# A change to a kernel

A Trainium2 kernel in Tile. Each change is traced through the code before it is run; then its result is given, and at the end why.

## The inputs

From the reference program:

~~~python
D_MODEL = 1024
BATCH = 1
SEQ = 512
DEPTH = 1
CHUNK = 64
N_HEADS_A = 4
HEAD_DIM_A = 64
WIDTH_A = N_HEADS_A * 2 * HEAD_DIM_A
Q_BLOCK = 128
N_HEADS_B = 8
HEAD_DIM_B = 64
WIDTH_B = N_HEADS_B * HEAD_DIM_B
N_PREV_CHUNKS = 8
REL_CLIP = 128
IN_COLS = 3 * WIDTH_A + 3 * WIDTH_B + 2 * D_MODEL
N_EXPERTS = 32
TOP_K = 4
D_FF = 1024
SWIGLU_ALPHA = 1.702
SWIGLU_LIMIT = 7.0
EXPERT_BLOCK = 128
DEEPNORM_ALPHA = (2 * DEPTH) ** 0.25
DEEPNORM_BETA = (8 * DEPTH) ** -0.25
LN_EPS = 1e-5
HEAD_DIM = D_MODEL // 16
NSA_HEADS = 6
NSA_KV_GROUPS = 2
NSA_HPG = NSA_HEADS // NSA_KV_GROUPS
CMP_BLOCK = 32
CMP_STRIDE = 16
CMP_HIDDEN = 2 * HEAD_DIM
SLC_BLOCK = 64
SLC_TOPN = 16
WINDOW = 512
NSA_QBLOCK = 64
FORCE_BONUS = 1000.0
NEG_BIG = -1e30
LB_FLOOR = 1e-30
SB_HEADS = 4
SB_QBLOCK = 128
HG_HEADS = 6
HG_KDIM = HEAD_DIM
HG_VDIM = HEAD_DIM
HG_CHUNK = 64
NUM_BUCKETS = 32
MAX_DISTANCE = 128
D_NSA = NSA_HEADS * HEAD_DIM
D_KV = NSA_KV_GROUPS * HEAD_DIM
D_SB = SB_HEADS * HEAD_DIM
def setup_inputs(seed=0):
    out = dict(first_inputs(seed))
    for name, value in second_inputs(seed + 1).items():
        if name != "x":
            out[name + "_2"] = value
    return out
def setup_inputs(seed=0):
    import zlib
    import numpy as np
    out = dict(_drawn_inputs(seed))
    spreads = {}
    factors = {'b_gate': 8.0,
     'lambda_q1': 24.477,
     'lambda_k1': 3.869,
     'lambda_q2': 4.906,
     'lambda_k2': 6.718,
     'subln_w': 5.452,
     'rel_bias': 8.0,
     'w_branch_b': 3.459,
     'b_router': 8.0,
     'b_exp_in': 8.0,
     'b_exp_out': 8.0,
     'cmp_pos_2': 8.0,
     'w_ck1_2': 5.547,
     'w_ck2_2': 5.529,
     'hg_norm_w_2': 5.943,
     'rel_bias_2': 5.089,
     'ln_b_2': 2.667}
    for name, (base, spread) in spreads.items():
        noise = np.random.default_rng([zlib.crc32(name.encode()), seed]).standard_normal(out[name].shape)
        drawn = base * np.exp(spread * noise) if base else spread * noise
        out[name] = jnp.asarray(drawn.astype(out[name].dtype))
    for name, factor in factors.items():
        out[name] = (out[name] * factor).astype(out[name].dtype)
    return out
~~~

## The kernel

This version passes the check below. Parts that the changes do not touch are left out, as marked.

~~~python
from contextlib import ExitStack, contextmanager
import numpy as np
import concourse.bacc as bacc
import concourse.bass as bass
import concourse.mybir as mybir
import concourse.tile as tile
from concourse._compat import with_exitstack
from concourse.bass_utils import run_bass_kernel_spmd
F32 = mybir.dt.float32
FR = mybir.dt.float32r
BF = mybir.dt.bfloat16
I32 = mybir.dt.int32
U32 = mybir.dt.uint32
AF = mybir.ActivationFunctionType
OP = mybir.AluOpType
AX = mybir.AxisListType
NEG = -1.0e30
ALPHA = 2.0 ** 0.25
NS, NH = 17, 10
LL = 4, 3
CE = 24
LP = 1
SM = 4
XO = "g0123"
MA, ME, MP, MV = 8, 14, 24, 34
HO, HI = 6, 3
W2 = 25
L2 = 1, 1
WC = 3
PV = (0,)
QT = "S"
MB = 0
SE = 12
PG = ()
FI = -1
RP = 1
HP = 50
F1, F2, F3 = "svpbqc", "h", "z"
WS, WN, WZ = 34, 78, 50
ZO = 3, 0, 1, 4, 2
FL, FS = 9, 3
RQ, LQ, S2 = 0, 0, 1
PO = ()
HK = ()
NL = "aAzZxyvw"
CH = "zZ"
# ... lines 47 to 53 stand in the diff
RL, RS = 3, 2
def mix_in(main, fill, nm, nf):
    i = j = 0
    for _ in main:
        i += 1
        while j * nm < i * nf:
            j += 1
            if next(fill, 1):
                break
    for _ in fill:
        pass
def weave(*gs):
    gs = [[0.0, 1.0 / n, g] for g, n in gs]
    while gs:
        x = min(gs, key=lambda x: x[0])
        x[0] += x[1]
        if next(x[2], 1):
            gs.remove(x)
        else:
            yield
class K:
    def __init__(self, tc, ctx, a, out, dbg):
        self.tc, self.nc, self.a, self.out, self.dbg = tc, tc.nc, a, out, dbg
        E = ctx.enter_context
        self.const = E(tc.tile_pool(name="const", bufs=1))
        self.S = E(tc.tile_pool(name="S", bufs=NS))
        self.W = E(tc.tile_pool(name="W", bufs=2))
        self.P = E(tc.tile_pool(name="P", bufs=2, space=bass.MemoryType.PSUM))
        self.D = E(tc.tile_pool(name="D", bufs=1, space=bass.MemoryType.DRAM))
        self.n = self.nsc = 0
        self.ws_init()
    def uid(self, s):
        self.n += 1
        return f"{s}_{self.n}"
    def slot(self, shape, dt=FR, name="s", tag=None):
        small = tag == "H" if tag else int(np.prod(shape[1:])) <= 1024
        return self.S.tile(shape, dt, name=self.uid(name), tag="H" if small else "S", bufs=NH if small else NS)
    def ps(self, shape, tag, bufs):
        return self.P.tile(shape, F32, name=self.uid(tag), tag=tag, bufs=bufs)
    def mm(self, shape=(128, 512)):
        return self.ps(list(shape), "mm", 4)
    def tp(self, shape=(128, 4, 128)):
        return self.ps(list(shape), "tp", 2)
    def sc(self, shape=(128, 512)):
        return self.ps(list(shape), "sc", 2)
    def scm(self):
        self.nsc += 1
        return self.mm() if SM and self.nsc % SM == 0 else self.sc()
    def w(self, shape, dt, tag, bufs=2):
        return self.W.tile(shape, dt, name=self.uid(tag), tag=tag, bufs=bufs)
    def mm3(self, out, l, r, start, stop, **kw):
        (lh, ll), (rh, rl) = l, r
        mm = self.nc.tensor.matmul
        mm(out, lh, rh, start=start, stop=False, **kw)
        mm(out, lh, rl, start=False, stop=False, **kw)
        return mm(out, ll, rh, start=False, stop=stop, **kw)
    def mm3s(self, ops, start, stop):
        for x, y in ((0, 0), (0, 1), (1, 0)):
            for out, l, r in ops:
                self.nc.tensor.matmul(out, l[x], r[y], start=start and x == y, stop=stop and x == 1)
    def split(self, src, hi, lo, scale=1.0, eng=None):
        nc = self.nc
        h = nc.scalar.activation(hi, src, AF.Copy, scale=scale)
        if scale == 1.0:
            l = (eng or nc.vector).tensor_tensor(lo, src, f(hi), op=OP.subtract)
        else:
            l = nc.vector.scalar_tensor_tensor(lo, src, scale, f(hi), op0=OP.mult, op1=OP.subtract)
        return h, l
    @contextmanager
    def behind(self, *ins):
        here = self.nc.cur_bb.bb.instructions
        with ExitStack() as st:
            for i in ins:
                if i is not None and any(x is i.ins for x in here):
                    st.enter_context(self.tc.issue_after(i.ins))
            yield
    def ws_init(self):
        self.plan, self.raws, self.ready = [], [], []
        self.ws_ld = self.ws_sp = self.ws_used = 0
        self.last_hi = self.last_lo = None
# ... lines 134 to 148 left out
    def ws_pump(self, nl, ns):
# ... lines 150 to 158 left out
        while self.ws_sp < min(ns, self.ws_ld):
# ... lines 160 to 167 left out
            self.last_hi, self.last_lo = self.split(raw, hi, lo, eng=self.nc.gpsimd if self.ws_sp - self.moe_at in PO else None)
# ... lines 169 to 202 left out
    def ln(self, x, g, b, out, kind, pool=1):
# ... lines 204 to 221 left out
        for i, sl in enumerate(sls):
            nc.scalar.activation(out[:, sl], x[:, sl], AF.Identity, scale=r[:, 1:2], bias=r[:, 2:3])
# ... lines 224 to 232 left out
    def block1(self):
# ... lines 234 to 331 left out
        def attn_a(u):
            qk, vt = units.pop(u), vts.pop(u)
            slope = 2.0 ** (-8.0 * (u + 1) / 4)
            bias = self.w([128, 512], F32, "bias", 3)
            nc.gpsimd.tensor_scalar(bias, self.dist, slope, None, op0=OP.mult)
            nc.gpsimd.memset(bias[0:64, 448:512], -NEG)
            o = self.mm()
            aT = self.slot([128, 4, 512], F32, "aT")
            vc = slice((u % 2) * 128, (u % 2) * 128 + 128)
            def finish(i, p0):
                self.pT(p0, i, aT[:, i, :])
                yield
                self.pv(o, i, lambda kt: vt[:, kt, vc], aT[:, i, :])
            last = None
            for i in range(4):
                kl = (i + 1) * 128
                (p0, s0), (p1, s1) = scores(qk, i, (bias, bias))
# ... lines 349 to 364 left out
            nc.scalar.activation(sq, ss, AF.Sqrt, scale=1.0 / 128, bias=self.eps)
# ... lines 366 to 369 left out
        def attn_b(j):
# ... lines 371 to 373 left out
            for s in range(2):
                hd = 2 * j + s
                bias = self.w([128, 512], F32, "bias", 3)
                nc.gpsimd.tensor_copy(bias[:, 0:256], nrb0[:, hd:hd + 1].to_broadcast([128, 256]))
                nc.scalar.dma_start(bias[:, 256:512], bass.AP(tensor=rbd.tensor, offset=rbd.offset + 384 * hd + 127,
                                                              ap=[[8 * 384 - 1, 128], [1, 256]]))
                nc.gpsimd.memset(bias[0:64, 448:512], -NEG)
                biases.append(bias)
            aTs = [self.slot([128, 4, 512], F32, "aT") for _ in range(2)]
# ... lines 383 to 406 left out
        def gate(n):
# ... lines 408 to 413 left out
            nc.scalar.activation(gts[jj][:, t, x, :], ps, AF.Tanh, scale=0.5, bias=hbg[:, j:j + 1])
# ... lines 415 to 508 left out
        self.look_l, self.look_s = OL, OS
# ... lines 510 to 513 left out
        h1d = self.D.tile([512, 1024], F32, name="h1d")
        self.h1d = h1d
        self.accd = self.D.tile([512, 1024], F32, name="accd")
        h1s, self.x0 = [], None
        self.oh0 = self.w([128, 4, 128], F32, "bias", 3)
        def sink(i, h1):
# ... lines 520 to 522 left out
            nc.scalar.dma_start(h1d[tk, :], h1)
# ... lines 524 to 526 left out
            if i == 3:
                with self.behind(self.last_mm):
# ... lines 529 to 604 left out
    def oh4(self, ixf):
        oh = self.w([128, 4, 32], F32, "oh4", 1)
        self.nc.vector.tensor_tensor(oh, self.iota32[:, None, :].to_broadcast([128, 4, 32]),
                                     ixf[:, :, None].to_broadcast([128, 4, 32]), op=OP.is_equal)
        return oh
# ... lines 610 to 617 left out
    def route(self, i):
# ... lines 619 to 626 left out
        ix = self.w([128, 8], U32, "ix")
        nc.vector.max_index(out=ix, in_max=mx, in_values=lg)
        ixf = self.ixf[:, i, :]
        nc.vector.tensor_copy(ixf, ix[:, 0:4])
        oh = self.oh4(ixf)
        sel = self.selb[:, i, :]
        with nc.allow_low_precision("ones and zeros"):
            nc.vector.tensor_reduce(out=sel, in_=oh.rearrange("p j e -> p e j"), axis=AX.X, op=OP.add)
# ... lines 635 to 650 left out
    def gates_of(self):
        nc, mx, ixf = self.nc, self.mx, self.ixf
        TT = nc.vector.tensor_tensor
        g4 = self.w([128, 4, 4], F32, "g4", 1)
        TT(g4, mx[:, :, 0:4], mx[:, :, 0:1].to_broadcast([128, 4, 4]), op=OP.subtract)
        nc.scalar.activation(g4, g4, AF.Exp)
        sm = self.w([128, 4], F32, "gsm", 1)
        nc.vector.tensor_reduce(out=sm, in_=g4, axis=AX.X, op=OP.add)
        nc.vector.reciprocal(sm, sm)
        TT(g4, g4, sm[:, :, None].to_broadcast([128, 4, 4]), op=OP.mult)
        p = self.w([128, 512], F32, "p", 4)
        oh = p.rearrange("p (i j e) -> p i j e", i=4, j=4)
        TT(oh, self.iota32[:, None, None, :].to_broadcast([128, 4, 4, 32]),
           ixf[:, :, :, None].to_broadcast([128, 4, 4, 32]), op=OP.is_equal)
        TT(oh, oh, g4[:, :, :, None].to_broadcast([128, 4, 4, 32]), op=OP.mult)
        nc.vector.tensor_reduce(out=self.G, in_=oh.rearrange("p i j e -> p i e j"), axis=AX.X, op=OP.add)
        self.split3(self.G, self.V[:, :, :, 2:5], p[:, 0:128].rearrange("p (i e) -> p i e", i=4))
# ... lines 668 to 685 left out
    def moe_xg(self):
        xg = self.slot([128, 2, 1024], F32, "xg")
        self.xg = [xg[:, i, :] for i in range(2)]
        for x in self.xg:
# ... lines 690 to 714 left out
    def ohT(self, e):
        nc, oh, tp = self.nc, self.onehot(e), self.tp()
        for i in range(4):
            nc.tensor.matmul(tp[:, i, :], oh[:, i, :], self.identb, start=True, stop=True)
# ... lines 719 to 721 left out
    def parts(self, e):
        return [self.V[:, i, e, :] for i in range(4)]
    def onehot(self, e, tag="oh"):
        oh = self.w([128, 4, 128], BF, tag, 3 if tag == "bias" else 1)
        self.last_oh = self.nc.vector.tensor_tensor(oh, self.iota1[:, None, :].to_broadcast([128, 4, 128]),
                                     self.posm[:, :, e:e + 1].to_broadcast([128, 4, 128]), op=OP.is_equal)
        return oh
    def index_mm(self, e, oh):
        ps = self.tp()
        for i in range(4):
            self.nc.tensor.matmul(ps[:, 0, :5], oh[:, i, :], self.V[:, i, e, :], start=i == 0, stop=i == 3)
        return ps
    def index_of(self, ps):
# ... lines 735 to 737 left out
        ix = self.w([128, 1], I32, "sx", 6)
        nc.vector.tensor_scalar(ix, sc[:, 1:2], self.pbig, None, op0=OP.add)
        return ix.bitcast(U32), sc[:, 4:5]
    def slots_of(self, oh, V):
        nc = self.nc
        ps = self.tp()
        for i in range(4):
            nc.tensor.matmul(ps[:, 0, :2], oh[:, i, :], V[i][:, 0:2], start=i == 0, stop=i == 3)
        ixf = self.w([128, 1], F32, "sxf")
        nc.vector.tensor_reduce(out=ixf, in_=ps[:, 0, 0:2], axis=AX.X, op=OP.add)
        ix = self.w([128, 1], I32, "sx", 6)
        nc.vector.tensor_scalar(ix, ixf, self.pbig, None, op0=OP.add)
        return ix.bitcast(U32)
    def gates_at(self, oh, V):
        nc = self.nc
        ps = self.tp()
        for i in range(4):
            nc.tensor.matmul(ps[:, 0, :3], oh[:, i, :], V[i][:, 2:5], start=i == 0, stop=i == 3)
# ... lines 756 to 758 left out
    def moe_gather(self, dst, src, ix):
        self.nc.gpsimd.indirect_dma_start(out=dst, out_offset=None, in_=src[:, :],
                                          in_offset=bass.IndirectOffsetOnAxis(ap=ix[:, 0:1], axis=0),
                                          bounds_check=511, oob_is_err=False)
        return dst
    def moe_sums(self, ix):
        y = self.slot([128, 1024], F32, "h4")
        return self.moe_gather(y, self.accd, ix)
    def t128(self, src, scale=1.0):
        xT = [self.slot([128, 8, 128], FR, "xT") for _ in range(2)]
        for _ in self.t128_in(xT, src, scale):
            pass
        return xT
    def t128_in(self, xT, src, scale=1.0, pairs=False):
        nc = self.nc
        for g in range(2):
            tp = self.tp()
            for k in range(4):
                c0 = k // 2 * 256 + k % 2
                nc.tensor.transpose(tp[:, k, :], src[g][:, c0:c0 + 255:2] if pairs else src[g][:, k * 128:(k + 1) * 128],
                                    self.ident)
            ks = slice(4 * g, 4 * g + 4)
            self.split(tp, xT[0][:, ks, :], xT[1][:, ks, :], scale)
            yield
    def moe_h(self, xT, ones, brow, get, hb=None, beside=None):
        nc = self.nc
        hb = hb or [self.mm() for _ in range(4)]
        for n in range(4):
            nc.tensor.matmul(hb[n], ones, brow[:, n * 512:(n + 1) * 512], start=True, stop=False)
        k = n = 0
        while k < 8:
            wh, wl = get()
            for c in range(0, wh.shape[1], 512):
                at = self.mm3(hb[n], (xT[0][:, k, :], xT[1][:, k, :]), (wh[:, c:c + 512], wl[:, c:c + 512]), False, k == 7)
                k, n = k + n // 3, (n + 1) % 4
                if beside and n == 0 and k < 8:
                    with self.tc.issue_after(at.ins):
                        next(beside, 0)
        for _ in beside or ():
            pass
        return hb
    def swiglu(self, hb):
        nc = self.nc
        r = []
        for n in range(2):
            t = self.w([128, 512], F32, "s", 2)
            u = self.w([128, 512], F32, "p", 4)
            with self.behind(self.last_hi):
                nc.scalar.activation(t, hb[n], AF.Tanh, scale=0.851)
                nc.scalar.activation(u, hb[2 + n], AF.Identity, bias=1.0)
            nc.vector.scalar_tensor_tensor(t, t, 1.0, hb[n], op0=OP.add, op1=OP.mult)
            nc.vector.tensor_scalar(u, u, 8.0, -6.0, op0=OP.min, op1=OP.max)
            nc.vector.scalar_tensor_tensor(u, t, GMAX, u, op0=OP.min, op1=OP.mult)
            r.append(u)
        return r
    def moe_y(self, aT, get, bank=None):
        yb = [(bank or self.sc)() for _ in range(2)]
        k = n = 0
        while k < 8:
            wh, wl = get()
            if len(wh.shape) == 3:
                wh, wl = (x.rearrange("p k c -> p (k c)") for x in (wh, wl))
            for c in range(0, wh.shape[1], 512):
                self.mm3(yb[n], (aT[0][:, k, :], aT[1][:, k, :]), (wh[:, c:c + 512], wl[:, c:c + 512]), k == 0, k == 7)
                k, n = k + n, 1 - n
        return yb
    def y_out(self, yb, y, ix, g):
        nc = self.nc
        with self.behind(self.last_lo):
            for n in range(2):
                ysl = y[:, n * 512:n * 512 + 512]
                nc.vector.scalar_tensor_tensor(ysl, yb[n], g, ysl, op0=OP.mult, op1=OP.add)
        nc.gpsimd.indirect_dma_start(out=self.accd[:, :], out_offset=bass.IndirectOffsetOnAxis(ap=ix[:, 0:1], axis=0),
                                     in_=y, in_offset=None, bounds_check=511, oob_is_err=False)
    def count(self):
        nc, c = self.nc, self.const
        pc = self.sc()
        for i in range(4):
            nc.tensor.matmul(pc[:, :32], self.onesb, self.selb[:, i, :], start=i == 0, stop=i == 3)
        self.xb = xb = c.tile([128, 32], F32, name="xb")
        nc.vector.tensor_scalar(xb, pc[:, :32], 128.0, None, op0=OP.is_gt)
        for n in (256.0, 384.0):
            nc.vector.scalar_tensor_tensor(xb, pc[:, :32], n, xb, op0=OP.is_gt, op1=OP.add)
        self.nx = c.tile([128, 2], F32, name="nx")
        nc.vector.tensor_reduce(out=self.nx[:, 0:1], in_=xb, axis=AX.X, op=OP.add)
# ... lines 844 to 853 stand in the diff
                cum, le, oe = t[:, 32:64], t[:, 64:96], t[:, 96:128]
                nc.vector.tensor_copy(jf, self.iota32[:, bass.ds(j, 1)])
                nc.vector.tensor_tensor_scan(cum, self.xb, self.iota32[:, 0:1].to_broadcast([128, 32]), 0.0, op0=OP.add, op1=OP.add)
                nc.vector.tensor_scalar(le, cum, jf, None, op0=OP.is_le)
                nc.vector.tensor_reduce(out=ef, in_=le, axis=AX.X, op=OP.add)
                nc.vector.tensor_tensor(le, le, self.xb, op=OP.mult)
                nc.vector.tensor_reduce(out=bf, in_=le, axis=AX.X, op=OP.add)
                nc.vector.tensor_tensor(bf, jf, bf, op=OP.subtract)
                nc.vector.tensor_scalar(bf, bf, 1.0, 128.0, op0=OP.add, op1=OP.mult)
                ei = self.w([128, 1], I32, "ovi", 1)
                nc.vector.tensor_copy(ei, ef)
                er = nc.sync.value_load(ei[0:1, 0:1], min_val=0, max_val=31)
                nc.vector.tensor_scalar(oe, self.iota32, ef, None, op0=OP.is_equal)
                pr = t[:, 128:256].rearrange("p (i e) -> p i e", i=4)
                pos = t[:, 4:8]
                oeb = oe[:, None, :].to_broadcast([128, 4, 32])
                nc.vector.tensor_tensor(pr, self.posm, oeb, op=OP.mult)
                nc.vector.tensor_reduce(out=pos, in_=pr, axis=AX.X, op=OP.add)
                nc.vector.tensor_scalar(pos, pos, bf, None, op0=OP.subtract)
                oh = self.w([128, 4, 128], BF, "oh", 1)
                nc.vector.tensor_tensor(oh, self.iota1[:, None, :].to_broadcast([128, 4, 128]),
                                        pos[:, :, None].to_broadcast([128, 4, 128]), op=OP.is_equal)
                V = self.w([128, 4, 5], BF, "ovV", 1)
                nc.vector.tensor_copy(V, self.V[:, :, 0, :])
                nc.vector.tensor_scalar(V[:, :, 0], pos, -1.0, self.pidx1, op0=OP.mult, op1=OP.add)
                nc.vector.tensor_tensor(pr, self.G, oeb, op=OP.mult)
                nc.vector.tensor_reduce(out=t[:, 12:16], in_=pr, axis=AX.X, op=OP.add)
# ... lines 881 to 887 stand in the diff
                e64 = self.w([64, 2], FR, "ove", 1)
                nc.vector.tensor_scalar(e64[:, 0:1], ecol[:64, :], ef[:64, :], None, op0=OP.is_equal)
                w1 = a["w_exp_in"][bass.ds(er, 1)].rearrange("o (k p) c -> p (o k) c", p=128)
                w2 = a["w_exp_out"][bass.ds(er, 1)].rearrange("o (k p) c -> p (o k) c", p=128)
                it = iter([w[:, k, c:c + 512] for w in (w1, w2) for k in range(8) for c in range(0, w.shape[2], 512)])
                def get():
                    raw, hi, lo = self.w([128, 512], F32, "bias", 3), self.w([128, 512], FR, "p", 4), self.w([128, 512], FR, "p", 4)
                    nc.sync.dma_start(raw, next(it))
                    self.split(raw, hi, lo)
                    return hi, lo
                hb = self.moe_h(xT, e64[:, 0:1].to_broadcast([64, 128]), self.bin[:64, :], get)
                aT = self.t128(self.swiglu(hb), 0.5)
                y = self.moe_sums(ix)
                self.y_out(self.moe_y(aT, get), y, ix, g)
    def moe(self):
        nc = self.nc
        self.look_l, self.look_s = LL
        self.ws_cap = self.moe_end
# ... lines 906 to 923 stand in the diff
            yb = self.moe_y(aT, self.ws_get)
            yt, g = self.slot([128, 2, 1024], FR, "yt"), gs.pop(e)
            for n in range(2):
                nsl = slice(512 * n, 512 * n + 512)
                self.split(yb[n], yt[:, 0, nsl], yt[:, 1, nsl], g)
            return yt
        def gates():
# ... lines 931 to 941 stand in the diff
                ix[2] = self.slots_of(ohs[2], self.parts(2))
                xg[2] = self.moe_gather(self.xg[0], self.h1d, ix[2])
                yield
                gates()
                yield
                yield
            elif r is not None:
                aT = [self.slot([128, 8, 128], FR, "xT") for _ in range(2)]
                yield from self.t128_in(aT, r, 0.5, True)
            if e < 31:
                x = xg.pop(e + 1)
                xT[e + 1] = [self.slot([128, 8, 128], FR, "xT") for _ in range(2)]
                yield from self.t128_in(xT[e + 1], [x[:, :512], x[:, 512:]])
            if 0 < e < 30:
                ps = self.index_mm(e + 2, oh)
                yield
                with self.behind(self.last_lo):
                    ix[e + 2], gs[e + 2] = self.index_of(ps)
                    xg[e + 2] = self.moe_gather(self.xg[e % 2], self.h1d, ix[e + 2])
            if e == 1:
                yield
# ... lines 963 to 979 stand in the diff
                self.look_s = LE
                self.acc_load()
                oT = [self.ohT(x) for x in (30, 31)]
                gT, b3 = self.out_bias()
            hb = self.moe_h(xT.pop(e), self.e64[:, e:e + 1].to_broadcast([128, 128]), self.bin, self.ws_get,
                            [x() for x in (self.sc, self.mm) * 2] if e == 1 else None, beside(e))
            r = self.swiglu(hb)
            if 0 < e < 31:
# ... lines 988 to 994 stand in the diff
                r = None
        self.ws_cap = self.moe_end + WC
        yt.append(y_parts(31))
        def last(i):
            ts = slice(128 * i, 128 * i + 128)
            for n in range(2):
                nsl = slice(512 * n, 512 * n + 512)
                ps = self.mm()
                nc.tensor.matmul(ps, gT[:, ts], b3[:, nsl], start=True, stop=False)
                for o, t in zip(oT, yt):
                    for x in range(2):
                        nc.tensor.matmul(ps, o[:, ts], t[:, x, nsl], start=False, stop=t is yt[1] and x == 1)
                av = self.acc[i // 2][:, i % 2, nsl]
                nc.vector.tensor_tensor(av, av, ps, op=OP.add)
        self.moe_last = last
    def softmax_exp(self, sc, kl, bias):
        nc = self.nc
        s = self.w([128, 512], F32, "s", 2)
        mn = self.w([128, 1], F32, "mn", 4)
        nc.vector.tensor_tensor_reduce(s[:, :kl], sc[:, :kl], bias, op0=OP.add, op1=OP.min, scale=1.0, scalar=3e38,
                                       accum_out=mn)
        p = self.w([128, 512], F32, "p", 4)
        sm = self.w([128, 1], F32, "sm", 6)
        nc.scalar.activation(p[:, :kl], s[:, :kl], AF.Exp, scale=-1.0, bias=mn, accum_out=sm)
        return p, sm
    def pT(self, p, i, aT):
        tp = self.tp()
        for kt in range(i + 1):
            self.nc.tensor.transpose(tp[:, kt, :], p[:, kt * 128:(kt + 1) * 128], self.ident)
        kl = 128 * i + 128
        self.nc.scalar.copy(aT[:, :kl], tp.rearrange("p k t -> p (k t)")[:, :kl])
    def pv(self, o, i, v, aT, start=True, stop=True):
        for kt in range(i + 1):
            self.nc.tensor.matmul(o[:, i * 128:(i + 1) * 128], v(kt), aT[:, kt * 128:(kt + 1) * 128],
                                  start=start and kt == 0, stop=stop and kt == i)
    def pv2(self, o, i, v, aT, start=True, stop=True):
        for kt in range(i + 1):
            for s in range(2):
                self.nc.tensor.matmul(o[64 * s:64 * s + 64, i * 128:(i + 1) * 128], v(s, kt), aT(s)[:, kt * 128:(kt + 1) * 128],
                                      start=start and kt == 0, stop=stop and kt == i)
    def block2_plan(self):
        w, a = self.a["w_in_2"], self.a
        c0 = 0
        for n in [512] + [128] * 10 + [256, 128, 18] + [128] * 7 + ["w_ck1_2", "w_cv1_2"] + [128] * 8:
            if isinstance(n, str):
                for x in range(2):
                    self.ws_add([128, 8, 128], (lambda r: r, a[n][1024 * x:1024 * x + 1024].rearrange("(k p) c -> p k c", p=128)),
                                joint=True)
            else:
                if n == 512:
                    self.ws_wide(w, c0)
                else:
                    self.ws_cols(w, c0, n)
                c0 += n
        for n in range(2):
            self.ws_wide(a["w_out_2"], n * 512)
    def block2_load(self):
        nc, c, a = self.nc, self.const, self.a
        cs = self.slot([128, 512], F32, "cst")
        nc.gpsimd.dma_start(cs, a["cst"][:, 0:512])
        lb = c.tile([128, 6, 3], F32, name="lb")
        nc.gpsimd.dma_start(lb[:, 0, :], a["hg_lb_2"])
        self.hnw = c.tile([128, 3], F32, name="hnw")
        nc.gpsimd.dma_start(self.hnw, a["hg_norm_w_2"])
        return cs, lb
    def block2_consts(self, cs, lb):
        nc, c, a = self.nc, self.const, self.a
        self.tmask = c.tile([128, 6, 64], mybir.dt.uint8, name="tmask")
        nc.vector.tensor_copy(self.tmask.rearrange("p a b -> p (a b)"), cs[:, :384])
        self.triI = c.tile([128, 128], F32, name="triI")
        nc.vector.tensor_copy(self.triI, cs[:, 384:512])
        tt, ts = nc.vector.tensor_tensor, nc.vector.tensor_scalar
        tt(lb[:, 1, :], lb[:, 0, :], lb[:, 0, :], op=OP.subtract)
        nc.scalar.activation(lb[:, 1, :], lb[:, 1, :], AF.Exp)
        nc.vector.reciprocal(lb[:, 2, :], lb[:, 1, :])
        tt(lb[:, 1, :], lb[:, 1, :], lb[:, 2, :], op=OP.mult)
        tt(lb[:, 1, :], lb[:, 1, :], lb[:, 1, :], op=OP.subtract)
        ts(lb[:, 2, :], lb[:, 1, :], 1e-30, None, op0=OP.max)
        ts(lb[:, 4, :], lb[:, 1, :], -1.0, 1.0, op0=OP.mult, op1=OP.add)
        nc.scalar.activation(lb[:, 5, :], lb[:, 4, :], AF.Ln)
        self.lb = lb
# ... lines 1076 to 1102 left out
    def block2(self):
# ... lines 1104 to 1299 left out
        def hgrn_in(j):
# ... lines 1301 to 1303 left out
            ACT(key, key, AF.Ln, bias=1.0)
            STT(key, f_, 0.0, key, op0=OP.min, op1=OP.subtract)
            ACT(lf, key, AF.Exp)
            ACT(lf, lf, AF.Ln, scale=lb[:, 4, j:j + 1], bias=lb[:, 2, j:j + 1])
            TT(key, key, f_, op=OP.subtract)
            ACT(key, key, AF.Exp, bias=lb[:, 5, j:j + 1])
# ... lines 1310 to 1362 left out
        def hgrn_out(j):
# ... lines 1364 to 1372 left out
            D = self.w([128, 4], F32, "hD")
# ... lines 1374 to 1419 left out
        def stick():
# ... lines 1421 to 1425 left out
            for j in range(2):
# ... lines 1427 to 1440 left out
                for l, z_ in zip(lr, z):
                    ACT(l, l, AF.Ln, bias=1.0)
# ... lines 1443 to 1474 left out
        def nsa():
# ... lines 1476 to 1499 left out
            for j in range(3):
                biases = []
                for s in range(2):
                    h = 3 * s + j
                    bias = self.w([128, 512], F32, "bias", 3)
                    nc.gpsimd.tensor_copy(bias[:, 0:256], self.t5f[:, h:h + 1].to_broadcast([128, 256]))
                    d = self.t5d
                    nc.sync.dma_start(bias[:, 256:512], bass.AP(tensor=d.tensor, offset=d.offset + 384 * h + 127,
                                                                ap=[[6 * 384 - 1, 128], [1, 256]]))
                    biases.append(bias)
# ... lines 1510 to 1517 left out
                def finish(i, br, ps):
                    aT = self.slot([128, 2, 512], F32, "aT")
                    for s, p0 in enumerate(ps):
                        self.pT(p0, i, aT[:, s, :])
                    yield
                    self.pv2(o, i, lambda s, kt: T["v"][:, br, kt, 64 * s:64 * s + 64], lambda s: aT[:, s, :],
# ... lines 1524 to 1555 left out
        def bias():
# ... lines 1557 to 1563 left out
        parts = {"s": P_stick, "v": P_v, "p": P_blocks, "c": P_compress, "q": P_nq, "b": bias, "h": P_zh, "z": P_z}
        fill = chain(P_fq(1), P_fq(2), *[parts[x]() for x in F1])
        mix_in(hgrn(), fill, 72, HF)
        st, ns = stick(), nsa()
        for _ in weave((chain(*[parts[x]() for x in F2]), W2), (some(st, SE), max(SE, 1))):
            pass
        for _ in weave((st, WS), (ns, WN), (chain(*[parts[x]() for x in F3]), WZ)):
# ... lines 1571 to 1585 left out
    def out_proj(self, mTh, mTl, res, hs, gn, bn, sink, kind, look=(OL2, OS2)):
# ... lines 1587 to 1683 left out
~~~

## The check

Each version is built for the chip and then run in the instruction-level simulator with its race detector on. The run must end, and the outputs must be finite and agree with the reference within bounds. A version can fail by a data race, a semaphore race, a deadlock, NaN or inf, wrong values, a read of memory that it has not written, or a refusal by the build. The simulator fills memory that was never written with NaN and refuses most reads of bytes that still belong to an earlier tile. Tile gives a tile its slot at its first write; tiles of one tag take their slots in the order in which the code first writes them, while other ready work may be reordered; a deadlock over slots is found when the kernel is built. The race detector takes semaphore waits and drains, with what follows from them, as order. Queue order serves between TensorE's matmuls and transposes, except in the row-tile case below; on another engine it does not order a compute instruction's write after an earlier compute instruction's read, whatever the distance. It also counts as data races, when nothing orders them, two engines on one PSUM bank and 32-partition quadrant, reads included; two matmuls from different row tiles of one tiling mode into one bank and quadrant; and two Pool instructions in which different Q7 cores both read or both write the same 16 partitions, the cores being counted from each operand's start partition. A wait on an engine's compute instruction covers its earlier compute instructions. Most reads of SBUF or PSUM bytes last written under another tensor's name are refused, padding included.

## Change 1, to the kernel above

~~~diff
--- before.py
+++ after.py
@@ -47,7 +47,7 @@
 LE = 1
 HF = 160
 GX = 10
-OL, OS, OL2, OS2, OE = 1, 1, 6, 0, 20
+OL, OS, OL2, OS2, OE = 1, 1, 6, 0, 0
 GMAX = 7.0 * (1.0 + float(np.tanh(7.0 * 0.851)))
 def f(ap):
     return ap.bitcast(F32)
@@ -844,10 +844,11 @@
         nxi = c.tile([128, 2], I32, name="nxi")
         nc.vector.tensor_copy(nxi[:, 0:1], self.nx[:, 0:1])
         self.nxi = nxi
-    def overflow(self, free):
+    def overflow(self):
         nc, a = self.nc, self.a
         n = nc.values_load(self.nxi[0:1, 0:1], min_val=0, max_val=16)
         with self.tc.If(n > 0):
+            self.gates_of()
             with self.tc.For_i(0, n, 1) as j:
                 t = self.slot([128, 256], F32, "ovf")
                 jf, ef, bf, ecol = (t[:, x:x + 1] for x in range(4))
@@ -881,7 +882,7 @@
                 self.split3(t[:, 12:16], V[:, :, 2:5], t[:, 16:20])
                 ix = self.slots_of(oh, [V[:, i, :] for i in range(4)])
                 g = self.gates_at(oh, [V[:, i, :] for i in range(4)])
-                x = self.moe_gather(self.xg[free], self.h1d, ix)
+                x = self.moe_gather(self.xg[0], self.h1d, ix)
                 xT = self.t128([x[:, :512], x[:, 512:]])
                 nc.vector.tensor_scalar(ecol, self.pidx, 32.0, -32.0, op0=OP.is_ge, op1=OP.mult)
                 nc.vector.tensor_tensor(ecol, ecol, self.pidx, op=OP.add)
@@ -906,18 +907,19 @@
         if MB == 1:
             self.moe_bias()
         ix, xg, xT, gs, sums = {}, {}, {}, {}, None
-        ohs = [None] * 3
         with self.behind(self.last_oh0):
-            ohs[1] = self.onehot(1, "bias")
+            oh = self.onehot(1)
         with self.behind(self.last_oh0, self.last_oh):
             self.ws_pump(self.ws_used + FL, self.ws_used + FS)
         xT[0] = [self.slot([128, 8, 128], FR, "xT") for _ in range(2)]
         with self.behind(self.last_x0, self.last_oh):
+            self.count()
             for g in range(2):
                 _, lo = self.split(self.x0[g], *(x[:, 4 * g:4 * g + 4, :] for x in xT[0]))
-            ix[1] = self.slots_of(ohs[1], self.parts(1))
+            ix[1] = self.slots_of(oh, self.parts(1))
             xg[1] = self.moe_gather(self.xg[1], self.h1d, ix[1])
-        aT = r = None
+        self.overflow()
+        aT = r = ohs = None
         def y(e):
             self.y_out(self.moe_y(aT, self.ws_get, self.mm if e == 0 else None), sums, ix.pop(e), gs.pop(e))
         def y_parts(e):
@@ -931,11 +933,10 @@
             with self.behind(self.last_lo):
                 self.gates_of()
         def beside(e):
-            nonlocal aT
+            nonlocal aT, ohs
             if e == 0:
                 with self.behind(self.last_lo):
-                    ohs[0] = self.onehot(0, "bias")
-                    ohs[2] = self.onehot(2, "bias")
+                    ohs = [self.onehot(x, "bias") for x in range(3)]
                 yield
                 ix[0] = self.slots_of(ohs[0], self.parts(0))
                 yield
@@ -963,17 +964,14 @@
                 for x in range(3):
                     gs[x] = self.gates_at(ohs[x], self.parts(x))
         for e in range(32):
-            if e == OE:
-                self.overflow(e % 2)
             if 0 < e < 30:
                 with self.behind(self.last_lo):
                     oh = self.onehot(e + 2)
-            if e == CE:
-                b2 = self.block2_load()
-            if e == CE + 2:
-                self.block2_consts(*b2)
-            if e == 1:
-                self.count()
+            with self.behind(self.last_lo):
+                if e == CE:
+                    b2 = self.block2_load()
+                if e == CE + 4:
+                    self.block2_consts(*b2)
             if 0 < e < 31:
                 sums = self.moe_sums(ix[e - 1])
             if e == 31:
@@ -988,7 +986,7 @@
                 y(e - 1)
             if e == 31:
                 yt = [y_parts(30)]
-            if e in (OE - 1, 31):
+            if e == 31:
                 aT = [self.slot([128, 8, 128], FR, "xT") for _ in range(2)]
                 for _ in self.t128_in(aT, r, 0.5, True):
                     pass
~~~

### Trace

1. The hunks in order.
- `OE` goes from 20 to 0.
- `overflow` loses `free`. It calls `self.gates_of()` inside `If(n > 0)`, touching `self.G`, `self.V[..., 2:5]` and the tags "g4", "gsm" and "p".
- The overflow gather goes to `self.xg[0]`.
- In `moe`, one-hot 1 moves from tag "bias" (3 slots) to tag "oh" (1 slot). `count()` moves ahead of the loop and uses an "sc" bank plus the const tiles `xb`, `nx` and `nxi`. `overflow()` runs once before expert 0.
- `beside(0)` builds all three "bias" one-hots, and `ohs` becomes nonlocal.
- The calls to `overflow` and `count` leave the loop. `block2_load` stays at e=24, `block2_consts` moves from 26 to 28, and both sit in `behind`.
- The early `aT` at e = OE-1 = 19 goes. Only e=31 keeps it.

2. Are the inputs of `count` written yet? It reads `self.selb` for i = 0..3, which `route(i)` fills by `tensor_reduce(out=sel, ...)`. `onehot(1)` already reads `posm`, which needs the routing of all four blocks. `xb`, `nx[:, 0:1]` and `nxi[:, 0:1]` are written in turn before `values_load(self.nxi[0:1, 0:1])`. Of `nx` and `nxi` only column 0 is read. `count` keeps its "sc" bank only until its two comparisons have read it.

3. Are the gates ready for an overflow ahead of expert 0? Overflow reads `self.G` in `tensor_tensor(pr, self.G, oeb)` and copies `self.V[:, :, 0, :]`, columns 2:5 included. In the old order, `gates()` in `beside(0)` wrote both long before e=20. Now the added `self.gates_of()` is the first writer, inside the If and ahead of the For_i. It reads `self.mx` and `ixf` for all blocks, which the routing wrote, and `iota32`. If n is 0, neither writer nor reader runs. `beside(0)` then calls `gates()` unconditionally, so `gates_at(ohs[x], ...)` and `out_bias` always find G and V written. The second pass writes equal values.

4. Is V disturbed between uses? `slots_of` reads `V[i][:, 0:2]` and `gates_of` writes 2:5. The copied `V` in overflow has columns 0 and 2:5 overwritten, and column 1 comes from the copy. No stale column is left for `slots_of` or `gates_at`.

5. Which rows does the gather into `self.xg[0]` clobber? `xg[1]` holds expert 1's rows, gathered before overflow. Expert 0's activations are in `xT[0]`, split from `self.x0`. `xg[0]` gets its first main-path gather in `beside(0)` as `xg[2]`, after overflow. So index 0 is the free half and index 1 survives. Gather rows past `bounds_check=511` keep old contents. The loop `for x in self.xg:` in `moe_xg` has its body left out, so what it initialises is not seen. The passing gather `xg[2]` used the same half as a first use too, with the same kind of padding rows, and `xg[1]` likewise. Any rows left by overflow are finite h1 rows and their outputs are scattered out of bounds.

6. What about `accd`? Overflow gathers it through `moe_sums(ix)` and scatters the sum. Old expert 0 did its first read-modify-write at e=1. Now the overflow blocks do theirs first. The writer that initialises `accd` is in left-out lines, either in the sink of block 1 or in the routing. The new read comes only a little earlier in code than `moe_sums(ix[0])` at e=1. No printed line between the two points initialises it. The adds may come in any order. The next gather of the DRAM tile waits on the scatter by Tile's tracking.

7. Slots of tag "H" (10). Shapes up to 1024 elements take it. On entry to overflow, `xT[0]` holds 2. One trip adds t (1), xT (2), aT (2) and y (1), so the peak is 8. The old place at e=20 had `xT[20]` (2) and the early `aT` (2), thus 10. The demand falls. `self.x0` is last read by the splits before the If.

8. Slots of tag "bias" (3). Overflow draws `raw` from it for every weight chunk. Had `ohs[1]` stayed there, one of three would be held across the loop. Now one-hot 1 is in "oh" (1 slot), and its last reader is `slots_of(oh, self.parts(1))` ahead of `self.overflow()`. Overflow's own "oh" tile then takes that slot. In `beside(0)` three "bias" one-hots fill the tag until `gates_at` has read them. No `bias` tile is asked for in between, since overflow is over by then. At e=1, `onehot(3)` uses "oh", which is free.

9. Other tags. "sx" has 6: `ix[1]` is held, overflow takes one per trip, then `ix[0]`, `ix[2]` and `ix[3]` follow, about four live. "p" has 4: `gates_of` uses one and frees it. In a trip, `swiglu` takes two, freed by `t128`, and each `get` takes hi and lo. PSUM: `moe_h` takes the four "mm" banks and `moe_y` the two "sc" banks, while "tp" serves the indices and transposes. None is held across the If by the main path. Overflow takes no new "S" slot. The weights that `ws_pump` prefetches stay put, and overflow fetches its own through `get`.

10. Does `behind` build a cycle or name an instruction outside the block? It adds an edge only when `any(x is i.ins for x in here)`, where `here` is the current basic block. After the If, `last_lo` and `last_oh` name instructions already traced. Before it, `count()` sits behind `last_x0` and `last_oh`, both already issued. All these edges point backwards.

11. Python scoping. `beside` declares `nonlocal aT, ohs`, and both are bound by `aT = r = ohs = None` in `moe`. Is `ohs` still None when `gates_at(ohs[x], ...)` runs? `beside(0)` is exhausted by `for _ in beside or ()` inside `moe_h`, so at e=1 it is a list. `index_mm(e + 2, oh)` reads the loop's `oh`, set for 0 < e < 30.

12. Removal of the e=19 branch. `r` is set by `swiglu`, so at e=20 `elif r is not None` makes `aT` inside `beside(20)` exactly as at e=10, and `y(19)` follows. At e=31 the explicit branch stays.

13. The `cst` tile lives from e=24 to e=28. "H" then holds xT[e] 2, aT 2, xT[e+1] 2, sums 1 and cst 1, thus 8 of 10. `lb` and `hnw` are const tiles. `block2_consts` at e=28 still precedes block 2. Its operands are unchanged.

14. Weighing: the riskiest new access is overflow's read of `self.G` and `V[..., 2:5]` ahead of `beside(0)`, closed by `self.gates_of()` inside the If. Next is the "bias" tag, closed by one-hot 1 moving to "oh". What stays open is the unseen initialisation of `accd` and the unseen weight-prefetch lines. No printed line shows a fault, so the forecast is a pass.

Verdict before the run: it passes the check (chance of passing: 83 in 100).

### Result

The version passed the check. It also gave the right result on a Trainium2 chip.

## Why change 1 passed

A near version deadlocked:

~~~text
DeadlockException: Deadlock detected!
Tile hS_3109_15386 (needed by I-15387, InstMemset from kernel.py::1383) is waiting for a slot of tag 'hS' of pool 'W' (bufs=2); all of that tag's slots are held by hS_3011_14663, hS_3053_15039.
Tile bias_852_3980 (needed by I-3870, BassTileConditionalBlock from kernel.py::850) is waiting for a slot of tag 'bias' of pool 'W' (bufs=3); only 1 of that tag's slots is held (by bias_818_3811), but this control-flow block can't start until as many are free as its body uses.
[cut]
~~~

From that version to this one:

~~~diff
--- before.py
+++ after.py
@@ -908,7 +908,6 @@
             self.moe_bias()
         ix, xg, xT, gs, sums = {}, {}, {}, {}, None
-        ohs = [None] * 3
         with self.behind(self.last_oh0):
-            ohs[1] = self.onehot(1, "bias")
+            oh = self.onehot(1)
         with self.behind(self.last_oh0, self.last_oh):
             self.ws_pump(self.ws_used + FL, self.ws_used + FS)
@@ -918,8 +917,8 @@
             for g in range(2):
                 _, lo = self.split(self.x0[g], *(x[:, 4 * g:4 * g + 4, :] for x in xT[0]))
-            ix[1] = self.slots_of(ohs[1], self.parts(1))
+            ix[1] = self.slots_of(oh, self.parts(1))
             xg[1] = self.moe_gather(self.xg[1], self.h1d, ix[1])
         self.overflow()
-        aT = r = None
+        aT = r = ohs = None
         def y(e):
             self.y_out(self.moe_y(aT, self.ws_get, self.mm if e == 0 else None), sums, ix.pop(e), gs.pop(e))
@@ -935,9 +934,8 @@
                 self.gates_of()
         def beside(e):
-            nonlocal aT
+            nonlocal aT, ohs
             if e == 0:
                 with self.behind(self.last_lo):
-                    ohs[0] = self.onehot(0, "bias")
-                    ohs[2] = self.onehot(2, "bias")
+                    ohs = [self.onehot(x, "bias") for x in range(3)]
                 yield
                 ix[0] = self.slots_of(ohs[0], self.parts(0))
~~~

The easiest place to break was the "bias" tag, with 3 slots. The `If` in `overflow` holds a loop whose `get` takes `raw` from that tag for each of 48 weight chunks.

The near version built `ohs[1] = self.onehot(1, "bias")` before `self.overflow()`, while `self.gates_at(ohs[x], self.parts(x))` reads it after. Its slot could not be released before the `If`. The message states the rule: a control-flow block "can't start until as many are free as its body uses". It names `BassTileConditionalBlock` waiting while one slot is held by `bias_818_3811`. The message gives no variable, but the lines that differ take only this tile out of "bias" ahead of the `If`, and the version then passes. The block waits for the slot, and the reader that frees it comes after the block. The `hS` line is likely a consequence of the stalled schedule.

Here `oh = self.onehot(1)` uses tag "oh", and its last reader, `self.slots_of(oh, self.parts(1))`, precedes the `If`. The body's own "oh" tile can follow. `ohs = [self.onehot(x, "bias") for x in range(3)]` rebuilds one-hot 1 afterwards. `self.gates_of()` inside the `If` covers the early reads of `self.G` and `V[:, :, 2:5]`.

The trace in hindsight. The forecast was right. Step 8 decided it: one-hot 1 left "bias" for "oh" and was last read before `overflow`. It did not state that the whole `If` waits for every slot its body uses, which the near run shows; step 14 ranked this risk second. One detail of step 2 is false: `count` reads its "sc" bank in three comparisons (128, 256 and 384), not two, which changes nothing in the outcome. Recounted, with all tiles of a trip taken as live at once: "H" needs at most 8 before expert 0 against 10 at the old place, and at most 8 with `cst`. Steps 2, 5 and 6 rested on left-out lines for `posm`, `moe_xg` and the initialisation of `accd`. The pass settles those doubts for the inputs run. The printed result does not say whether n exceeded 0, so the overflow body may not have been exercised.

To carry over. When a conditional or loop moves earlier in a Tile kernel, list every tile written before it and read after it, and check that each tag still has as many free slots as the block's body uses for the tiles it first writes.
